# A change to a kernel

A Trainium2 kernel in Tile. Each change is traced through the code before it is run; then its result is given, and at the end why.

## The inputs

From the reference program:

~~~python
D_MODEL = 1024
BATCH = 1
SEQ = 1024
DEPTH = 1
D_MIX = D_MODEL
RET_WIDTH = D_MIX // 2
RET_HEADS = 4
RET_HEAD_DIM = RET_WIDTH // RET_HEADS
RET_CHUNK = 128
ROPE_BASE = 10000.0
SSM_WIDTH = D_MIX - RET_WIDTH
SSM_GROUP = 16
SSM_GROUPS = SSM_WIDTH // SSM_GROUP
SSM_STATE = 64
DT_MIN = 1e-3
DT_MAX = 1e-1
D_FF = 4 * D_MODEL
NORM_EPS = 1e-6
IN_COLS = 4 * RET_WIDTH + SSM_WIDTH
_first_inputs = first_inputs
CTX_LEN = 256
GRID_W = 64
D_SSM = D_MODEL
SSM_HEADDIM = 64
SSM_HEADS = D_SSM // SSM_HEADDIM
SSM_GROUPS_2 = 2
D_STATE = 128
D_CONV = 5
CHUNK = 128
D_POOL = D_MODEL
POOL_WINDOWS = (2, 4, 8, 16)
POOL_GROUP = D_POOL // len(POOL_WINDOWS)
D_MIX_2 = D_SSM + D_POOL
D_XBC = D_SSM + 2 * SSM_GROUPS_2 * D_STATE
D_IN_PROJ = D_SSM + D_XBC + 2 * SSM_HEADS + D_POOL
D_FF_2 = 4 * D_MODEL
EPS = 1e-6
IN_SPLITS = (D_SSM, D_SSM + D_XBC, D_SSM + D_XBC + 2 * SSM_HEADS)
_first_inputs_2 = second_inputs
_narrow_inputs = second_inputs
_drawn_inputs = setup_inputs
def setup_inputs(seed=0):
    out = dict(first_inputs(seed))
    for name, value in second_inputs(seed + 1).items():
        if name != "x":
            out[name + "_2"] = value
    return out
def setup_inputs(seed=0):
    import zlib
    import numpy as np
    out = dict(_drawn_inputs(seed))
    spreads = {}
    factors = {}
    for name, (base, spread) in spreads.items():
        noise = np.random.default_rng([zlib.crc32(name.encode()), seed]).standard_normal(out[name].shape)
        drawn = base * np.exp(spread * noise) if base else spread * noise
        out[name] = __import__('jax').numpy.asarray(drawn.astype(out[name].dtype))
    for name, factor in factors.items():
        out[name] = (out[name] * factor).astype(out[name].dtype)
    return out
~~~

## The kernel

This version passes the check below. Parts that the changes do not touch are left out, as marked.

~~~python
import math
from contextlib import ExitStack
import concourse.bass as bass
# ... lines 4 to 9 stand in the diff
ALU = mybir.AluOpType
MULT, ADD, SUB = ALU.mult, ALU.add, ALU.subtract
P = 128
MAGIC = float(1.5 * 2**23)
EPS = 1e-6
# ... lines 15 to 18 left out
WINDOWS = (2, 4, 8, 16)
def flat(ap):
    return ap.rearrange("p a b -> p (a b)")
class Pipe:
    def __init__(self, makers, period):
        self.makers, self.period, self.tick, self.active = list(makers), period, 0, []
    def step(self):
        if self.makers and self.tick % self.period == 0:
            self.active.append(self.makers.pop(0)())
        self.tick += 1
        self.active = [g for g in self.active if next(g, self) is not self]
    def busy(self):
        return bool(self.active or self.makers)
class Kern:
    def __init__(self, tc, ctx, A, out, dbg=None):
        self.tc, self.nc, self.A, self.out, self.dbg = tc, tc.nc, A, out, dbg or {}
# ... lines 35 to 37 left out
        self.cst = e(tc.tile_pool(name="cst", bufs=1))
        self.wp = e(tc.tile_pool(name="wp", bufs=1))
        self.ap = e(tc.tile_pool(name="act", bufs=1))
        self.dr = e(tc.tile_pool(name="dr", bufs=1, space=bass.MemoryType.DRAM))
        self.psp = e(tc.tile_pool(name="ps", bufs=1, space=bass.MemoryType.PSUM))
        nc = self.nc
        self.ident = self.const("ident", [P, P])
        self.mhalf = self.cst.tile([P, 16], F32, name="mhalf")
        nc.vector.memset(self.mhalf, -0.5)
        self.x1 = self.dr.tile([8, P, 1024], F32, name="x1d")
        self.x2 = self.dr.tile([8, P, 1024], F32, name="x2d")
        self.x3 = self.dr.tile([8, P, 1024], F32, name="x3d")
        self.hc_d = self.dr.tile([P, 8, 256], F32, name="hc_d")
        self.ada_d = self.dr.tile([8, 1024], F32, name="ada_d")
    def const(self, name, shape, pool=None):
        t = (pool or self.cst).tile(shape, F32, name="c_" + name)
        self.nc.sync.dma_start(t, self.A[name])
        return t
# ... lines 56 to 58 left out
    def row(self, src, n, pool, tag=None, bufs=1):
        t = pool.tile([P, n], F32, tag=tag or "row", name="row", bufs=bufs)
        self.nc.sync.dma_start(t, src.to_broadcast([P, n]))
        return t
    def small(self, n=1):
        return self.cst.tile([P, 16], F32, tag="small", name="small", bufs=12)[:, 0:n]
    def ps(self, tag="mm"):
        bufs = {"mm": 3, "tr": 2, "aux": 3}[tag]
        return self.psp.tile([P, 512], F32, tag=tag, name="ps_" + tag, bufs=bufs)
    def wunit(self, src):
        nc = self.nc
        raw = self.wp.tile([P, 1024], F32, tag="raw", name="raw", bufs=2)
        nc.sync.dma_start(raw, src)
        hi = self.wp.tile([P, 1024], F32R, tag="whi", name="whi", bufs=5)
        lo = self.wp.tile([P, 1024], F32R, tag="wlo", name="wlo", bufs=5)
        nc.scalar.copy(hi, raw)
        nc.vector.tensor_tensor(lo, raw, hi.bitcast(F32), SUB)
        return hi, lo
    def actT(self):
        return (self.ap.tile([P, 8, 512], F32R, tag="ah", name="ah", bufs=2),
                self.ap.tile([P, 8, 512], F32R, tag="al", name="al", bufs=2))
    def mm3(self, ps, ah, al, bh, bl, first, last):
        mm = self.nc.tensor.matmul
        mm(ps, ah, bh, start=first, stop=False)
        mm(ps, ah, bl, start=False, stop=False)
        mm(ps, al, bh, start=False, stop=last)
    def split(self, hi, lo, src):
        self.nc.scalar.copy(hi, src)
        self.nc.vector.tensor_tensor(lo, src, hi.bitcast(F32), SUB)
    def rstd(self, ss, n, out=None):
        c = ss.shape[1]
        ms = self.small(c)
        self.nc.vector.tensor_scalar(ms, ss, 1.0 / n, EPS, MULT, ADD)
        r = self.small(c) if out is None else out
        self.nc.gpsimd.tensor_tensor(r, ms, self.mhalf[:, 0:c], ALU.pow)
        return r
    def sumsq(self, src, junk):
        ss = self.small(1)
        self.nc.scalar.activation(junk, src, AF.Square, accum_out=ss)
        return ss
    def transposes(self, src, dst_hi, dst_lo, tok, k0=0, nk=8):
        nc = self.nc
        for q in range(nk // 4):
            ps = self.ps("tr").rearrange("p (a b) -> p a b", b=P)
            for j in range(4):
                c = (4 * q + j) * P
                nc.tensor.transpose(ps[:, j], src[:, c:c + P], self.ident)
            ks = slice(k0 + 4 * q, k0 + 4 * q + 4)
            self.split(dst_hi[:, ks, tok], dst_lo[:, ks, tok], ps)
    def norm_T(self, src, pool, a_row, sh_row, xT, t):
        nc = self.nc
        h = pool.tile([P, 1024], F32, tag="p4", name="nh", bufs=3)
        r = self.rstd(self.sumsq(src, h), 1024)
        nc.vector.scalar_tensor_tensor(h, src, r, a_row, MULT, MULT)
        if sh_row is not None:
            (nc.vector if t % 2 else nc.gpsimd).tensor_tensor(h, h, sh_row, ADD)
        hi, lo = xT
        self.transposes(h, hi, lo, slice(t * P, t * P + P))
    def mark(self, first):
        bb = self.nc.cur_bb.bb.instructions
        want = {E.DVE, E.Activation} if first else {E.PE}
        todo = set(want)
        for i in reversed(bb):
            if i.engine in todo:
                self.anchor[i.engine] = i.name
                todo.discard(i.engine)
                if not todo:
                    break
    def side(self, step):
        n0 = len(self.nc.cur_bb.bb.instructions)
        step()
        for i in self.nc.cur_bb.bb.instructions[n0:]:
            a = self.anchor.get(i.engine)
            if a is not None:
                self.tc.add_manual_dep(i, a, mybir.DependencyInfo(mybir.DependencyClass.NoSync,
                                                                  mybir.DependencyReason.DATA), reason="side")
    def stationary(self, unit, xT, ps, c0=0, nk=8, n=512, kk0=0):
        wh, wl = unit
        xh, xl = xT
        for kt in range(nk):
            c = slice(c0 + kt * P, c0 + kt * P + P)
            self.mm3(ps[:, 0:n], wh[:, c], wl[:, c], xh[:, kk0 + kt, 0:n], xl[:, kk0 + kt, 0:n],
                     kt == 0, kt == nk - 1)
    def moving(self, src, xTs, evac):
        units = [self.wunit(src[i]) for i in range(4)]
        for t in range(8):
            self.mark(True)
            xh, xl = xTs[t // 4]
            tok = slice((t % 4) * P, (t % 4) * P + P)
            ps = self.ps("mm")
            for kt in range(8):
                wh, wl = units[kt // 2]
                c = slice((kt % 2) * 512, (kt % 2) * 512 + 512)
                self.mm3(ps, xh[:, kt, tok], xl[:, kt, tok], wh[:, c], wl[:, c], kt == 0, kt == 7)
# ... lines 153 to 167 stand in the diff
                hh = pool.tile([P, 512], F32R, tag="hh", name="hh", bufs=4)
# ... lines 169 to 180 stand in the diff
                    for i in range(2):
                        self.mm3(ps, hid[i][0][:, ts], hid[i][1][:, ts], ws[i][0][:, ns], ws[i][1][:, ns],
                                 i == 0, i == 1)
                    a = acc[t][:, ns]
                    if b == 0:
# ... lines 186 to 193 stand in the diff
            h0 = ff1(u1, 0)
            if pend:
# ... lines 196 to 201 stand in the diff
            ff2(b, 0, h0, u2)
            if b == nb - 1:
                h1 = ff1(u1, 1)
            if side is not None:
# ... lines 206 to 211 stand in the diff
        n = x.shape[1]
        def T(nm, dt=F32):
            return pool.tile([P, n], dt, tag=tag, name="pe_" + nm, bufs=bufs)
        xc, k, r, q = T("xc"), T("k"), T("r"), T("q")
# ... lines 216 to 230 left out
        if minus1 is not None:
# ... lines 232 to 234 left out
        n, bufs = b.shape[1], NP2
# ... lines 236 to 261 left out
    def cmul(self, eng, outr, outi, ar, ai, br, bi, t):
        eng.tensor_tensor(outr, ar, br, MULT)
        eng.tensor_tensor(t, ai, bi, MULT)
        eng.tensor_tensor(outr, outr, t, SUB)
        eng.tensor_tensor(outi, ar, bi, MULT)
        eng.tensor_tensor(t, ai, br, MULT)
        eng.tensor_tensor(outi, outi, t, ADD)
    def prenorm1(self, xTs):
        with self.tc.tile_pool(name="p0", bufs=1, reuse_waits="tile") as p0:
            g = None
            for t in range(8):
                x = p0.tile([P, 1024], F32, tag="x", name="x", bufs=4)
                self.nc.sync.dma_start(x, self.A["x"][t])
                if g is None:
                    g = self.row(self.A["norm_mix_pre"], 1024, p0)
                self.norm_T(x, p0, g, None, xTs[t // 4], t % 4)
    def s5_params(self, p):
        nc, v = self.nc, self.nc.vector
        A = self.A
# ... lines 281 to 286 left out
        sgn = self.const("sgn", [P, 1], p)
# ... lines 288 to 298 left out
        self.psincos(p, flat(ang), sn, cs, cm1)
# ... lines 300 to 344 left out
        v.tensor_scalar(flat(lrs), flat(pw), sgn, None, MULT)
        v.tensor_scalar(flat(lin), flat(pi), -1.0, None, MULT)
        sns = T("sns", 256).rearrange("p (m g) -> p m g", g=32)
        v.tensor_scalar(flat(sns), flat(sn), sgn, None, MULT)
        tabs = []
        for nm, n, first in (("j", 16, 1), ("i", 8, 5)):
# ... lines 351 to 356 left out
            while m < n:
# ... lines 358 to 362 left out
            tabs.append((c, s))
        self.s5 = dict(R=R, mr=mr, mi=mi, lrs=lrs, lin=lin, tabs=tabs)
    def s5_part(self, p, e, U_d, Y_d):
        nc, v, g = self.nc, self.nc.vector, self.nc.gpsimd
        A, s5 = self.A, self.s5
        gs = slice(4 * e, 4 * e + 4)
# ... lines 369 to 378 left out
        def combine(out, x, y, tr, ti, n):
            sh = [P, 4, n, 16]
            bx, by = (z.unsqueeze(2).to_broadcast(sh) for z in (x, y))
# ... lines 382 to 384 left out
            v.tensor_tensor(out, bx, br, MULT)
# ... lines 386 to 388 left out
        CL = p.tile([P, 4, 9, 16], F32, tag="p4", name="s5cl", bufs=4)
# ... lines 390 to 394 left out
        ps = quads("tr")
# ... lines 396 to 399 left out
        ps = quads("aux")
# ... lines 401 to 422 left out
        ps = quads("aux")
# ... lines 424 to 443 left out
        yield
# ... lines 445 to 450 left out
        yield
        ps = quads("aux")
# ... lines 453 to 458 left out
        yield
        nc.sync.dma_start(Y_d[:, gs, :], Y)
    def retention_chunk(self, p, n, q, k, v, st, yr, sg_d):
# ... lines 462 to 465 left out
        for src, dst in ((k, kT), (q, qT)):
            ps = b3(self.ps("tr"))
            for h in range(NH):
                nc.tensor.transpose(ps[:, h], src[:, h], self.ident)
            nc.scalar.copy(dst, ps)
        sg = T("sg")
        nc.sync.dma_start(flat(sg), sg_d[n])
        yield
        ps = b3(self.ps("aux"))
# ... lines 475 to 491 left out
        yield
# ... lines 493 to 527 left out
    def block1_mix(self, xTs, mixTs):
        nc, d, g = self.nc, self.nc.vector, self.nc.gpsimd
        A = self.A
# ... lines 531 to 533 left out
        with self.tc.tile_pool(name="pa", bufs=1, reuse_waits="tile") as p:
            self.triu = self.const("triu", [P, P], p)
            units = [self.wunit(A["w_u"][ct]) for ct in range(4)]
            uTs = [p.tile([P, 8, P], F32, tag="p4", name="uT", bufs=4) for ct in range(4)]
            ud = U_d.rearrange("(s c) g n -> s c g n", c=16)
            for h in range(2):
                for ct in range(4):
                    ps = self.ps("mm")
                    self.stationary(units[ct], xTs[h], ps)
# ... lines 543 to 548 left out
            st = dict(cos=self.const("cos", [P, 8, 64], p), sin=self.const("sin", [P, 8, 64], p),
                      gC=self.const("gC", [P, NH], p), xi=self.const("xi", [P, NH], p),
                      xi2=self.const("xi2", [P, NH], p), vs=self.const("vs", [P, NH], p),
                      gain=self.row(A["ret_gn_gain"], 512, p).rearrange("p (h c) -> p h c", h=NH), R=None)
            self.s5_params(p)
            self.s5_d = self.const("s5_d", [P, 32], p)
            s5 = Pipe([lambda e=e: self.s5_part(p, e, U_d, Y_d) for e in range(8)], 3)
            ret = Pipe([], 1)
            vt, kt, yr = {}, {}, {}
            def step():
                ret.step()
                s5.step()
# ... lines 561 to 564 left out
            def ek(t, ps):
                kt[t] = self.rope(p, ps, t, st)
            def eq(t, ps):
                q = self.rope(p, ps, t, st)
                ret.makers.append(lambda: self.retention_chunk(p, t, q, kt.pop(t), vt.pop(t), st, yr, sg_d))
# ... lines 570 to 573 left out
            for src, evac in (("w_gate", eg), ("w_v", ev), ("w_k", ek), ("w_q", eq)):
                for _ in self.moving(A[src], xTs, evac):
                    self.side(step)
            while s5.busy() or ret.busy():
                self.side(step)
            mixTs += [self.actT(), self.actT()]
            for t in range(8):
                hi, lo = mixTs[t // 4]
                self.transposes(flat(yr[t]), hi, lo, slice((t % 4) * P, (t % 4) * P + P), 0, 4)
            yT = [[], []]
            yd = Y_d.rearrange("(t c) g n -> c t g n", c=16)
            for ct in range(4):
                raw = p.tile([P, 8, P], F32, tag="p4", name="yraw", bufs=4)
                for gl in range(8):
                    nc.sync.dma_start(raw[gl * 16:gl * 16 + 16], yd[:, :, ct * 8 + gl])
                for h in range(2):
                    hi = p.tile([P, 512], F32R, tag="p2", bufs=NP2, name="yhi")
                    lo = p.tile([P, 512], F32R, tag="p2", bufs=NP2, name="ylo")
                    src = raw[:, :, 64 * h:64 * h + 64]
                    v8 = lambda z: z.rearrange("p (n t) -> p t n", t=8)
                    nc.scalar.copy(v8(hi), src)
                    d.tensor_tensor(v8(lo), src, v8(hi).bitcast(F32), SUB)
                    yT[h].append((hi, lo))
            units = [self.wunit(A["w_glu"][ct]) for ct in range(4)]
            for h in range(2):
                for ct, (wh, wl) in enumerate(units):
                    pa, pb = self.ps("mm"), self.ps("mm")
                    for ps, o in ((pb, 4), (pa, 0)):
                        for kt_ in range(4):
                            c = slice((o + kt_) * P, (o + kt_) * P + P)
                            self.mm3(ps, wh[:, c], wl[:, c], yT[h][kt_][0], yT[h][kt_][1], kt_ == 0, kt_ == 3)
                    sg = p.tile([P, 512], F32, tag="p2", bufs=NP2, name="glu")
                    nc.scalar.activation(sg, pb, AF.Sigmoid)
# ... lines 607 to 613 stand in the diff
            def f(t, ps):
                if n == 0:
# ... lines 616 to 642 stand in the diff
        cols = []
        for nm in ("c_col", "cc_col"):
            raw = self.const(nm, [P, 8])
            c = self.cst.tile([P, 8], F32, name="s" + nm)
# ... lines 647 to 668 stand in the diff
                nc.sync.dma_start(b, A["b_ada"][:, jn * 512:jn * 512 + 512])
                v.tensor_tensor(b, ps[0:1], b, ADD)
                if j in gains:
                    g = p.tile([P, 512], F32, tag="r", name="ag", bufs=2)[0:1]
                    nc.sync.dma_start(g, A[gains[j]][:, ns])
                    if j in (1, 4):
                        v.scalar_tensor_tensor(b, b, 1.0, g, ADD, MULT)
# ... lines 676 to 688 stand in the diff
            yield
            for q in range(2):
                ps = self.ps("tr").rearrange("p (a b) -> p a b", b=P)
                for i in range(4):
# ... lines 693 to 697 left out
            yield
    def conv_stage(self, pc, xTs):
        nc, d, g = self.nc, self.nc.vector, self.nc.gpsimd
        A = self.A
        self.xs_d = self.dr.tile([10, P, 1024], F32, name="xs_d")
# ... lines 703 to 708 stand in the diff
            for q in range(2):
                raw = p.tile([P, 4, 256], F32, tag="hcr", name="hcr", bufs=2)
                nc.sync.dma_start(raw, self.hc_d[:, 4 * q:4 * q + 4])
                self.split(hc[0][:, 4 * q:4 * q + 4], hc[1][:, 4 * q:4 * q + 4], raw)
            W = 1286
            post = Pipe([], 1)
            for group in ((12, 8, 9), (0, 1, 2), (3, 4, 5), (6, 7, 10), (11,)):
                units, xps = {}, {}
                for u in group:
                    units[u] = self.wunit(A["w_xbc"][u])
                    xps[u] = xp = p.tile([P, W], F32, tag="xp", name="xp", bufs=4)
                    for c in (0, 258, 1284):
                        g.memset(xp[:, c:c + 2], 0.0)
                    if u in (10, 11):
                        g.memset(xp[:, 2:258], 0.0)
                for xT, n, c0 in ((xTs[0], 512, 260), (hc, 256, 2), (xTs[1], 512, 772)):
                    for u in group:
                        if n == 256 and u in (10, 11):
                            continue
                        self.mark(True)
                        ps = self.ps("mm")
                        self.stationary(units[u], xT, ps, n=n)
                        self.mark(False)
                        nc.scalar.copy(xps[u][:, c0:c0 + n], ps[:, 0:n])
                        if c0 == 772:
                            post.makers.append(lambda u=u, xp=xps[u]: self.conv_unit(pc, p, u, xp, cw, cb))
                        self.side(post.step)
            while post.busy():
                self.side(post.step)
    def conv_unit(self, pc, p, u, xp, cw, cb):
        nc, d = self.nc, self.nc.vector
        if u == 12:
            yield from self.dt_stage(pc, p, xp)
            return
        y = p.tile([P, 1286], F32, tag="cy", name="cy", bufs=3)[:, 0:1282]
        d.tensor_scalar(y, xp[:, 0:1282], cw[:, u, 0:1], cb[:, u:u + 1], MULT, ADD)
        for k in range(1, 5):
            d.scalar_tensor_tensor(y, xp[:, k:k + 1282], cw[:, u, k:k + 1], y, MULT, ADD)
        nc.scalar.activation(y, y, AF.Silu)
        yield
        yield
        if u >= 8:
            nc.sync.dma_start(self.bcT_d[u - 8], y[:, 258:1282])
        if u < 10:
            tok = p.tile([P, 10, P], F32, tag="ctok", name="ctok", bufs=2)
            for q, (a, b) in enumerate(((0, 4), (4, 8), (8, 10))):
# ... lines 755 to 759 left out
            yield
            dst = self.xs_d[:, :, u * P:u * P + P] if u < 8 else self.B_d[:, :, (u - 8) * P:(u - 7) * P]
            nc.sync.dma_start(dst.rearrange("t p c -> p t c"), tok)
    def dt_stage(self, pc, p, dtT):
        nc, d, g = self.nc, self.nc.vector, self.nc.gpsimd
        A = self.A
# ... lines 766 to 768 left out
        ps = self.ps("tr")
# ... lines 770 to 773 left out
        yield
        bias = self.row(A["dt_bias"], 32, p, "dtb")
# ... lines 776 to 790 left out
        d.tensor_tensor(flat(dt), q, m, ADD)
        al = self.row(A["a_log"], 32, p, "alog")
        a = p.tile([P, 32], F32, name="aneg")
        self.pexp(p, al, a, None, "dtt", 10)
# ... lines 795 to 801 stand in the diff
        h3 = lambda ps, i: ps[:, 160 * i:160 * i + 160].rearrange("p (c h) -> p c h", h=16)
        cs, la, ex, w, dec = ([None, None] for _ in range(5))
        for i in range(2):
            r = p.tile([P, 10, 16], F32, tag="dAi", name="dAi", bufs=2)
            g.tensor_scalar(r, t3(dA)[:, :, 16 * i:16 * i + 16], 1.0, 0.0, MULT, ADD)
            nc.tensor.matmul(pc_[:, 160 * i:160 * i + 160], self.triu2 if i == 0 else tril, flat(r), start=True, stop=True)
            nc.tensor.matmul(pl[:, 160 * i:160 * i + 160], ones, flat(r), start=True, stop=True)
# ... lines 809 to 816 left out
        yield
        for i in range(2):
            pt = self.ps("tr")
            nc.tensor.transpose(pt[:, 0:P], flat(cs[i][:, 2:10]), self.ident)
            rt = p.tile([P, P], F32, tag="acsT", name="acsT", bufs=2)
            nc.scalar.copy(rt, pt[:, 0:P])
# ... lines 823 to 826 left out
    def ssd_parts(self, p):
# ... lines 828 to 831 left out
        def T(nm):
            return p.tile([P, 1024], F32, tag="p4", name="sd" + nm, bufs=NP4)
        st = self.sst = {"F": None, "B": None}
        order = [("F", 0), ("F", 1), ("B", 1), ("B", 0)] + [("B", c + 2) for c in range(7, -1, -1)]
        dsk = self.row(self.A["d_skip"], 16, p, "dsk")
        def load(ci):
            xs = p.tile([P, 1024], F32, tag="xs", name="xs", bufs=2)
            nc.sync.dma_start(xs, self.xs_d[ci])
            B = p.tile([P, 256], F32, tag="Bt", name="Bt", bufs=3)
            nc.sync.dma_start(B, self.B_d[ci])
            return xs, B
        def state_part(k, ci):
# ... lines 844 to 846 left out
            if k == "B" and ci == 2:
                yield
                nc.sync.dma_start(self.sb_d[0], st["B"])
                return
            xs, B = load(ci)
            xw = T("xw")
            g.tensor_tensor(h64(xw), h64(xs), hb(S["w"][i][:, ci]), MULT)
            yield
# ... lines 855 to 857 left out
            yield
        def fwd(c, gr):
            ci = c + 2
            hs, gs = slice(gr * 8, gr * 8 + 8), slice(gr * 512, gr * 512 + 512)
            sh = [P, 8, P]
            if gr == 0:
                xs, B = load(ci)
# ... lines 865 to 870 left out
                self.cur[c] = xs, B, bcT, sBin, y, CB, coef
            xs, B, bcT, sBin, y, CB, coef = self.cur[c]
            rows = []
            for i in range(2):
                r = p.tile([P, 8, P], F32, tag="rows", name="rows", bufs=3)
                k0 = c * 16 + gr * 8
                nc.sync.dma_start(flat(r), self.rows_d[i].rearrange("k t -> (k t)").unsqueeze(0)[
                    :, k0 * P:(k0 + 8) * P].to_broadcast([P, 1024]))
                rows.append(r)
            En = T("E").rearrange("p (h t) -> p h t", h=8)
            D = T("D").rearrange("p (h t) -> p h t", h=8)
            g.tensor_tensor(En, rows[0], S["cs"][0][:, ci, hs].unsqueeze(2).to_broadcast(sh), SUB)
            for h in range(8):
                hh = gr * 8 + h
                nc.scalar.activation(D[:, h], self.triu2, AF.Identity, bias=S["dt"][:, ci, 16 + hh:17 + hh],
                                     scale=S["dd"][:, ci, hh:hh + 1])
            yield
            if gr == 0:
# ... lines 889 to 899 left out
                g.tensor_tensor(h64(y), h64(xs), hb(coef), MULT)
                xw = self.xws[c] = T("xw")
                g.tensor_tensor(h64(xw), h64(xs), hb(S["w"][0][:, ci]), MULT)
            for h in range(8):
                hh = gr * 8 + h
                d.scalar_tensor_tensor(En[:, h], rows[1][:, h], S["cs"][1][:, ci, hh:hh + 1], En[:, h], SUB, ALU.min)
            nc.scalar.activation(En, En, AF.Exp)
            yield
            d.tensor_tensor(En, En, CB[:, gr:gr + 1].to_broadcast(sh), MULT)
            d.tensor_tensor(En, En, D, MULT)
            for i, s in ((0, st["F"]), (1, sBin)):
                po = self.ps("aux")
                nc.tensor.matmul(po, bcT[:, 2 + gr], s[:, gs], start=True, stop=True)
                for h in range(8):
                    hh = gr * 8 + h
                    hc = slice(hh * 64, hh * 64 + 64)
                    d.scalar_tensor_tensor(y[:, hc], po[:, h * 64:h * 64 + 64], S["ex"][i][:, ci, hh:hh + 1], y[:, hc],
                                           MULT, ADD)
            yield
            py = self.ps("aux")
            for h in range(8):
                hh = gr * 8 + h
                nc.tensor.matmul(py[:, h * 64:h * 64 + 64], En[:, h], xs[:, hh * 64:hh * 64 + 64],
                                 start=True, stop=True)
            d.tensor_tensor(y[:, gs], y[:, gs], py, ADD)
            if gr == 1:
                if c < 7:
                    self.advance(p, "F", ci, self.xws[c], B)
                yield
# ... lines 929 to 932 left out
    def advance(self, p, k, ci, xw, B):
# ... lines 934 to 936 left out
        n = p.tile([P, 1024], F32, tag="p4", name="sds", bufs=NP4)
        if s is not None:
            g.tensor_tensor(h64(n), h64(s), self.ssd["dec"][i][:, ci].unsqueeze(2).to_broadcast([P, 16, 64]), MULT)
        for gr in range(2):
# ... lines 941 to 943 left out
            if s is None:
# ... lines 945 to 948 left out
    def block2_mix(self, xTs, yTs):
        nc, d, g = self.nc, self.nc.vector, self.nc.gpsimd
        A = self.A
# ... lines 952 to 956 left out
        with self.tc.tile_pool(name="pc", bufs=1, reuse_waits="tile") as pc:
            self.triu2 = self.const("triu", [P, P], pc)
            self.conv_stage(pc, xTs)
            with self.tc.tile_pool(name="sd", bufs=1, reuse_waits="tile") as p:
                w_row = self.row(A["ssm_norm_w"], 1024, p, "wrow")
                states, fwd = self.ssd_parts(p)
                ssd = Pipe(states + fwd, 1)
# ... lines 964 to 967 left out
                def ez1(t, ps):
                    y = p.tile([P, 1024], F32, tag="p4", name="yg", bufs=NP4)
                    nc.sync.dma_start(y, self.y_d[t])
                    z = p.tile([P, 1024], F32, tag="p4", name="z1", bufs=NP4)
# ... lines 972 to 978 left out
                    r = self.rstd(ss, 512)
                    for i in range(2):
                        c = slice(512 * i, 512 * i + 512)
# ... lines 982 to 985 left out
                def step():
                    n[0] += 1
                    want = n[0] * NSTEP // 24
                    while n[1] < want:
                        ssd.step()
                        n[1] += 1
                NSTEP = len(ssd.makers) + 4
                for _ in self.moving(A["w_z"][0], xTs, ez0):
                    self.side(step)
                for c0 in (0, 4):
                    units = [self.wunit(A["w_u2"][ct]) for ct in range(c0, c0 + 4)]
                    for h in range(2):
                        for i in range(4):
                            self.mark(True)
                            ps = self.ps("mm")
                            self.stationary(units[i], xTs[h], ps)
                            self.mark(False)
# ... lines 1003 to 1005 left out
                            self.side(step)
                while ssd.busy():
                    self.side(ssd.step)
                for t, _ in enumerate(self.moving(A["w_z"][1], xTs, ez1)):
                    if t % 4 == 3:
                        yTs.append(self.actT())
                        for i in range(t - 3, t + 1):
                            self.transposes(y2.pop(i), *yTs[-1], slice((i % 4) * P, (i % 4) * P + P))
# ... lines 1014 to 1027 stand in the diff
                nc.scalar.copy(c[:, :, hw:64 + hw], u)
                r = bx[1][:, 0:(16 + w) * 64].rearrange("p (r x) -> p r x", x=64)
                g.memset(r[:, 0:hw], 0.0)
                g.memset(r[:, 16 + hw:16 + w], 0.0)
                n, s = 64 + w, 1
                while s < w:
# ... lines 1034 to 1036 left out
                    eng.tensor_tensor(o, c[:, :, 0:k], c[:, :, s:s + k], ADD)
                    s *= 2
                n, s = 16 + w, 1
                while s < w:
                    n -= s
                    k = 16 if 2 * s == w else n
                    eng.tensor_tensor(r[:, 0:k], r[:, 0:k], r[:, s:s + k], ADD)
                    s *= 2
                m = r[:, 0:16]
                rc3 = rc.rearrange("p (r x) -> p r x", x=64)
                eng.tensor_tensor(m, m, rc3, MULT)
                eng.tensor_tensor(u, m, u, SUB)
                for h in range(2):
                    hi = p.tile([P, 512], F32R, tag="dh", name="dh", bufs=8)
                    lo = p.tile([P, 512], F32R, tag="dl", name="dl", bufs=8)
                    self.split(hi, lo, flat(u)[:, h * 512:h * 512 + 512])
                    self.dpool[gi, kt, h] = (hi, lo)
            yield
    def pool_mm(self, p, h, pmT, psc, units):
        nc, d = self.nc, self.nc.vector
        hi, lo = pmT
        for gi in range(4):
            wh, wl = units[gi // 2]
            for dt_ in range(2):
                ps = self.ps("mm")
                for kt in range(2):
                    c0 = (gi % 2) * 512 + kt * 256 + dt_ * P
                    c = slice(c0, c0 + P)
                    xh, xl = self.dpool[gi, kt, h]
                    self.mm3(ps, wh[:, c], wl[:, c], xh, xl, kt == 0, kt == 1)
                k = gi * 2 + dt_
                nc.scalar.activation(hi[:, k], ps, AF.Copy, scale=psc[:, k:k + 1])
                d.scalar_tensor_tensor(lo[:, k], ps, psc[:, k:k + 1], hi[:, k].bitcast(F32), MULT, SUB)
    def out_y(self, yTs, pmTs):
        nc = self.nc
        A = self.A
        self.part_d = self.dr.tile([8, P, 1024], F32, name="part_d")
        with self.tc.tile_pool(name="py", bufs=1, reuse_waits="tile") as p:
            psc = self.const("pool_scale", [P, 8], p)
            prep = self.pool_prep(p)
            def evac(n):
                def f(t, ps):
                    o = p.tile([P, 512], F32, tag="po", name="po", bufs=2)
                    nc.scalar.copy(o, ps)
# ... lines 1081 to 1088 stand in the diff
                if t % 4 == 3:
                    units = [self.wunit(A["w_pool"][i]) for i in range(2)]
                    pmTs.append(self.actT())
# ... lines 1092 to 1146 stand in the diff
    return np.ascontiguousarray(w.reshape(k // P, P, n // P, P).transpose(2, 1, 0, 3)).reshape(n // P, P, k)
def _moving(w):
    import numpy as np
    k, n = w.shape
    a = w.reshape(k // 256, 2, P, n // 512, 512).transpose(3, 0, 2, 1, 4)
    return np.ascontiguousarray(a).reshape(n // 512, k // 256, P, 1024)
def prepare(I):
    import numpy as np
    I = {k: np.asarray(v) for k, v in I.items()}
# ... lines 1156 to 1160 left out
    R["triu"] = np.triu(np.ones((P, P), f))
    R["tril"] = np.tril(np.ones((P, P), f))
    R["sgn"] = np.concatenate([np.ones((64, 1), f), -np.ones((64, 1), f)])
    for n in ("norm_mix_pre", "norm_mix_post", "ret_gn_gain", "norm_mlp_pre", "norm_mlp_post"):
        R[n] = I[n]
    w = I["w_in"][0]
    for i, n in enumerate(("w_q", "w_k", "w_v", "w_gate")):
# ... lines 1168 to 1191 left out
    R["w_out"] = _moving(I["w_out"][0])
    R["w_ff1"] = _stationary(I["w_ff1"][0])
    R["w_ff2"] = I["w_ff2"][0].reshape(32, P, 1024)
# ... lines 1195 to 1215 left out
    rc = []
    for wd in WINDOWS:
        cnt = lambda n: (np.clip(np.arange(n) + wd // 2, 0, n) - np.clip(np.arange(n) - wd // 2, 0, n)).astype(np.float64)
        rc.append((1.0 / np.outer(cnt(16), cnt(64))).astype(f).reshape(-1))
    R["rcnt"] = np.stack(rc)
    wo = I["w_out_2"][0]
    R["w_o2y"], R["w_o2p"] = _moving(wo[:1024]), _moving(wo[1024:])
    R["w_mlp1"] = _stationary(I["w_mlp1_2"][0])
    R["w_mlp2"] = I["w_mlp2_2"][0].reshape(32, P, 1024)
    return {k: cc(v) for k, v in R.items()}
def kernel(**inputs):
    import concourse.bacc as bacc
    from concourse.bass_utils import run_bass_kernel_spmd
    arrays = prepare(inputs)
    nc = bacc.Bacc("TRN2", target_bir_lowering=False, num_devices=1)
    A = {k: nc.dram_tensor("in_" + k, v.shape, mybir.dt.from_np(v.dtype), kind="ExternalInput").ap()
         for k, v in arrays.items()}
# ... lines 1233 to 1238 left out
~~~

## The check

Each version is built for the chip and then run in the instruction-level simulator with its race detector on. The run must end, and the outputs must be finite and agree with the reference within bounds. A version can fail by a data race, a semaphore race, a deadlock, NaN or inf, wrong values, a read of memory that it has not written, or a refusal by the build. The simulator fills memory that was never written with NaN and refuses most reads of bytes that still belong to an earlier tile. Tile gives a tile its slot at its first write; tiles of one tag take their slots in the order in which the code first writes them, while other ready work may be reordered; a deadlock over slots is found when the kernel is built. The race detector takes semaphore waits and drains, with what follows from them, as order. Queue order serves between TensorE's matmuls and transposes, except in the row-tile case below; on another engine it does not order a compute instruction's write after an earlier compute instruction's read, whatever the distance. It also counts as data races, when nothing orders them, two engines on one PSUM bank and 32-partition quadrant, reads included; two matmuls from different row tiles of one tiling mode into one bank and quadrant; and two Pool instructions in which different Q7 cores both read or both write the same 16 partitions, the cores being counted from each operand's start partition. A wait on an engine's compute instruction covers its earlier compute instructions. Most reads of SBUF or PSUM bytes last written under another tensor's name are refused, padding included.

## Change 1, to the kernel above

~~~diff
--- before.py
+++ after.py
@@ -4,6 +4,7 @@
 import concourse.tile as tile
 from concourse import mybir
 F32 = mybir.dt.float32
+BF16 = mybir.dt.bfloat16
 F32R = mybir.dt.float32r
 I32 = mybir.dt.int32
 AF = mybir.ActivationFunctionType
@@ -153,15 +154,17 @@
             self.mark(False)
             evac(t, ps)
             yield
-    def ffn(self, xTs, w1, w2, pool, finish, side=None):
+    def ffn(self, xTs, w1, w2, pool, finish, fin, side=None):
         nc = self.nc
         acc = [None] * 8
         nb = 16
         def ff1(units, h):
             out = []
             for u in units:
+                self.mark(True)
                 ps = self.ps("mm")
                 self.stationary(u, xTs[h], ps)
+                self.mark(False)
                 r = pool.tile([P, 512], F32, tag="r", name="r", bufs=2)
                 nc.scalar.activation(r, ps, AF.Relu)
                 nc.gpsimd.tensor_tensor(r, r, r, MULT)
@@ -169,12 +172,16 @@
                 hl = pool.tile([P, 512], F32R, tag="hl", name="hl", bufs=4)
                 self.split(hh, hl, r)
                 out.append((hh, hl))
+                if fin.busy():
+                    self.side(fin.step)
+                    self.side(fin.step)
             return out
         def ff2(b, h, hid, ws):
             for t in range(4 * h, 4 * h + 4):
                 if b == 0:
                     acc[t] = pool.tile([P, 1024], F32, tag=f"acc{t}", name=f"acc{t}", bufs=1)
                 ts = slice((t % 4) * P, (t % 4) * P + P)
+                self.mark(True)
                 for n in range(2):
                     ns = slice(n * 512, n * 512 + 512)
                     ps = self.ps("aux" if n else "mm")
@@ -186,8 +193,11 @@
                         nc.vector.tensor_copy(a, ps)
                     else:
                         nc.vector.tensor_tensor(a, a, ps, ADD)
+                self.mark(False)
                 if b == nb - 1:
-                    finish(t, acc[t])
+                    fin.makers.append(lambda: finish(t, acc[t]))
+                if fin.busy():
+                    self.side(fin.step)
         pend = None
         for b in range(nb):
             u1 = [self.wunit(w1[2 * b + i]) for i in range(2)]
@@ -196,6 +206,8 @@
                 ff2(b - 1, 1, *pend)
             if side is not None:
                 next(side, None)
+            while b == 0 and fin.busy():
+                self.side(fin.step)
             if b < nb - 1:
                 h1 = ff1(u1, 1)
             u2 = [self.wunit(w2[2 * b + i]) for i in range(2)]
@@ -206,6 +218,8 @@
                 next(side, None)
             pend = (h1, u2)
         ff2(nb - 1, 1, *pend)
+        while fin.busy():
+            fin.step()
     def pexp(self, pool, x, out, minus1=None, tag="p2", bufs=None):
         bufs = bufs or NP2
         v = self.nc.vector
@@ -607,7 +621,7 @@
                     d.tensor_tensor(sg, sg, pa, MULT)
                     hi, lo = mixTs[h]
                     self.split(hi[:, 4 + ct], lo[:, 4 + ct], sg)
-    def out_proj(self, pool, blocks, mixTs, partial, finish):
+    def out_proj(self, pool, blocks, mixTs, partial, finish, fin):
         nc = self.nc
         acc = {}
         def evac(n):
@@ -616,27 +630,53 @@
                     acc[t] = pool.tile([P, 1024], F32, tag=f"acc{t}", name=f"acc{t}", bufs=1)
                 a = acc[t][:, n * 512:n * 512 + 512]
                 if partial is not None:
-                    pt = pool.tile([P, 512], F32, tag="part", name="part", bufs=2)
+                    pt = pool.tile([P, 512], F32, tag="r", name="part", bufs=2)
                     nc.sync.dma_start(pt, partial[t][:, n * 512:n * 512 + 512])
                     nc.vector.tensor_tensor(a, ps, pt, ADD)
                 else:
                     nc.vector.tensor_copy(a, ps)
                 if n == 1:
-                    finish(t, acc[t])
+                    fin.makers.append(lambda: finish(t, acc[t]))
             return f
         for n in range(2):
-            yield from self.moving(blocks[n], mixTs, evac(n))
-    def residual(self, pool, t, acc, g_row, x_src, x_dst):
-        nc = self.nc
-        x = pool.tile([P, 1024], F32, tag="xin", name="xin", bufs=2)
+            for _ in self.moving(blocks[n], mixTs, evac(n)):
+                self.side(fin.step)
+                self.side(fin.step)
+    def finish(self, pool, t, acc, g_row, x_src, x_dst, norm=None):
+        nc, d, g = self.nc, self.nc.vector, self.nc.gpsimd
+        x = pool.tile([P, 1024], F32, tag="xin", name="xin", bufs=4)
         nc.sync.dma_start(x, x_src[t])
-        j = pool.tile([P, 1024], F32, tag="p4", name="rj", bufs=3)
-        r = self.rstd(self.sumsq(acc, j), 1024)
-        nc.vector.scalar_tensor_tensor(acc, acc, r, g_row, MULT, MULT)
-        nc.gpsimd.tensor_tensor(x, x, acc, ADD)
-        if x_dst is not None:
-            nc.sync.dma_start(x_dst[t], x)
-        return x
+        junk = lambda: pool.tile([P, 1024], BF16, tag="araw", name="junk", bufs=2)
+        r = self.rstd(self.sumsq(acc, junk()), 1024)
+        yield
+        d.scalar_tensor_tensor(acc, acc, r, g_row(), MULT, MULT)
+        g.tensor_tensor(x, x, acc, ADD)
+        yield
+        nc.sync.dma_start(x_dst[t], x)
+        if norm is None:
+            return
+        a_row, sh_row, xT = norm
+        r = self.rstd(self.sumsq(x, junk()), 1024)
+        yield
+        j = pool.tile([P, 1024], F32, tag="p4", name="nh", bufs=2)
+        d.scalar_tensor_tensor(j, x, r, a_row(), MULT, MULT)
+        if sh_row is not None:
+            (d if t % 2 else g).tensor_tensor(j, j, sh_row(), ADD)
+        yield
+        self.transposes(j, *xT(t // 4), slice((t % 4) * P, (t % 4) * P + P))
+    def lazy(self, src, pool):
+        box = []
+        def get():
+            if not box:
+                box.append(self.row(src, 1024, pool, "rowt", 3))
+            return box[0]
+        return get
+    def lazy_act(self, out):
+        def get(h):
+            while len(out) <= h:
+                out.append(self.actT())
+            return out[h]
+        return get
     def ada(self, p):
         nc, v = self.nc, self.nc.vector
         A = self.A
@@ -647,22 +687,22 @@
             nc.scalar.activation(c, raw, AF.Silu)
             cols.append(c)
         gains = {1: "pre_mix_g", 2: "post_mix_g", 4: "pre_mlp_g", 5: "post_mlp_g"}
-        for jn in range(12):
+        jobs = [(jn, cols[0], jn // 2) for jn in range(12)]
+        jobs[4:4] = [(jn, cols[1], 6 + jn // 2) for jn in range(4)]
+        for jn, c, r in jobs:
             j, n = jn // 2, jn % 2
             ns = slice(n * 512, n * 512 + 512)
-            todo = [(cols[0], j)] + ([(cols[1], 6 + j)] if j < 2 else [])
-            accs = [p.tile([P, 512], F32, tag="aacc", name="aacc", bufs=2) for _ in todo]
+            acc = p.tile([P, 512], F32, tag="aacc", name="aacc", bufs=1)
             for kt in range(8):
                 w = p.tile([P, 512], F32, tag="araw", name="araw", bufs=2)
                 nc.sync.dma_start(w, A["w_ada"][kt * P:kt * P + P, jn * 512:jn * 512 + 512])
-                for (c, _), acc in zip(todo, accs):
-                    if kt == 0:
-                        v.tensor_scalar(acc, w, c[:, 0:1], None, MULT)
-                    else:
-                        v.scalar_tensor_tensor(acc, w, c[:, kt:kt + 1], acc, MULT, ADD)
-                if kt in (3, 7):
+                if kt == 0:
+                    v.tensor_scalar(acc, w, c[:, 0:1], None, MULT)
+                else:
+                    v.scalar_tensor_tensor(acc, w, c[:, kt:kt + 1], acc, MULT, ADD)
+                if kt == 3:
                     yield
-            for (_, r), acc in zip(todo, accs):
+            if True:
                 ps = self.ps("tr")
                 nc.tensor.matmul(ps[0:1], self.ones[:, 0:1], acc, start=True, stop=True)
                 b = p.tile([P, 512], F32, tag="r", name="ab", bufs=2)[0:1]
@@ -676,13 +716,14 @@
                     else:
                         v.tensor_tensor(b, b, g, MULT)
                 nc.sync.dma_start(self.ada_d[r:r + 1, ns], b)
-        yield
+            if jn % 2:
+                yield
         for t in range(2):
-            x = p.tile([P, 1024], F32, tag="xin", name="cx", bufs=2)
+            x = p.tile([P, 1024], F32, tag="xin", name="cx", bufs=4)
             nc.sync.dma_start(x, A["ctx"][t])
             a_row = self.row(self.ada_d[7:8], 1024, p, "rowt", 3)
             s_row = self.row(self.ada_d[6:7], 1024, p, "rowt", 3)
-            h = p.tile([P, 1024], F32, tag="p4", name="ch", bufs=3)
+            h = p.tile([P, 1024], F32, tag="p4", name="ch", bufs=2)
             r = self.rstd(self.sumsq(x, h), 1024)
             v.scalar_tensor_tensor(h, x, r, a_row, MULT, MULT)
             v.tensor_tensor(h, h, s_row, ADD)
@@ -703,6 +744,7 @@
         self.B_d = self.dr.tile([10, P, 256], F32, name="B_d")
         self.bcT_d = self.dr.tile([4, P, 1024], F32, name="bcT_d")
         with self.tc.tile_pool(name="cv", bufs=1, reuse_waits="tile") as p:
+            p.tile([P, 1286], F32, tag="xp", name="xp", bufs=4)
             cw = self.const("conv_w", [P, 12, 5], p)
             cb = self.const("conv_b", [P, 12], p)
             hc = (p.tile([P, 8, 256], F32R, name="hch"), p.tile([P, 8, 256], F32R, name="hcl"))
@@ -795,7 +837,8 @@
         dA = T("dA")
         d.scalar_tensor_tensor(t3(dA), dt, -1.0, a.unsqueeze(1).to_broadcast([P, 10, 32]), MULT, MULT)
         S = self.ssd = dict(dt=dt)
-        tril, ones = self.const("tril", [P, P], p), self.ones
+        tril, ones = self.const("tril", [P, P], p), p.tile([P, P], F32, name="ones2")
+        g.memset(ones, 1.0)
         pc_, pl = self.ps("aux"), self.ps("aux")
         yield
         yield
@@ -1014,14 +1057,14 @@
     def pool_prep(self, p):
         nc, d, g = self.nc, self.nc.vector, self.nc.gpsimd
         self.dpool = {}
-        for gi, w in enumerate(WINDOWS):
+        for gi, w in reversed(list(enumerate(WINDOWS))):
             rc = self.row(self.A["rcnt"][gi:gi + 1], 1024, p, "rc", 2)
             for kt in range(2):
                 u = p.tile([P, 16, 64], F32, tag="bu", name="bu", bufs=2)
                 nc.sync.dma_start(flat(u), self.u_d[gi * 2 + kt])
                 hw = w // 2
-                eng = [d, g][kt]
-                bx = [p.tile([P, 2048], F32, tag="bx", name="bx", bufs=3) for _ in range(2)]
+                eng = g if (gi, kt) in ((3, 1), (1, 1)) else d
+                bx = [p.tile([P, 2048], F32, tag="bx", name="bx", bufs=4) for _ in range(2)]
                 c = bx[0][:, 0:16 * (64 + w)].rearrange("p (r x) -> p r x", x=64 + w)
                 g.memset(c[:, :, 0:hw], 0.0)
                 g.memset(c[:, :, 64 + hw:64 + w], 0.0)
@@ -1081,8 +1124,7 @@
                     nc.sync.dma_start(self.part_d[t][:, n * 512:n * 512 + 512], o)
                 return f
             for t, _ in enumerate(self.moving(A["w_o2y"][0], yTs, evac(0))):
-                if t % 2:
-                    next(prep, None)
+                self.side(lambda: next(prep, None))
             for _ in prep:
                 pass
             for t, _ in enumerate(self.moving(A["w_o2y"][1], yTs, evac(1))):
@@ -1092,55 +1134,44 @@
                     self.pool_mm(p, t // 4, pmTs[-1], psc, units)
     def run(self):
         nc, tc, A = self.nc, self.tc, self.A
-        self.ones = self.cst.tile([P, P], F32, name="ones")
+        self.ones = self.cst.tile([P, 1], F32, name="ones")
         nc.vector.memset(self.ones, 1.0)
         xTs = [self.actT(), self.actT()]
         self.prenorm1(xTs)
         mixTs = []
         self.block1_mix(xTs, mixTs)
-        hTs = []
+        hTs, cTs, yTs, pmTs, mTs = [], [], [], [], []
         with tc.tile_pool(name="pb", bufs=1, reuse_waits="tile") as pb:
-            g_post = self.row(A["norm_mix_post"], 1024, pb, "rowt", 3)
-            g_pre = self.row(A["norm_mlp_pre"], 1024, pb, "rowt", 3)
-            def fin_mix(t, acc):
-                if t % 4 == 0:
-                    hTs.append(self.actT())
-                x = self.residual(pb, t, acc, g_post, A["x"], self.x1)
-                self.norm_T(x, pb, g_pre, None, hTs[t // 4], t % 4)
-            for _ in self.out_proj(pb, [A["w_out"][0], A["w_out"][1]], mixTs, None, fin_mix):
-                pass
-            cTs, rows = [], {}
-            def fin_ffn(t, acc):
-                if not rows:
-                    rows["g"] = self.row(A["norm_mlp_post"], 1024, pb, "rowt", 3)
-                    rows["a"] = self.row(self.ada_d[1:2], 1024, pb, "rowt", 3)
-                    rows["s"] = self.row(self.ada_d[0:1], 1024, pb, "rowt", 3)
-                if t % 4 == 0:
-                    cTs.append(self.actT())
-                x = self.residual(pb, t, acc, rows["g"], self.x1, self.x2)
-                self.norm_T(x, pb, rows["a"], rows["s"], cTs[t // 4], t % 4)
-            self.ffn(hTs, A["w_ff1"], A["w_ff2"], pb, fin_ffn, self.ada(pb))
-        yTs, pmTs, mTs = [], [], []
+            self.early_tags(pb, True)
+            fin = Pipe([], 1)
+            g_post, g_pre = self.lazy(A["norm_mix_post"], pb), self.lazy(A["norm_mlp_pre"], pb)
+            to = self.lazy_act(hTs)
+            self.out_proj(pb, A["w_out"], mixTs, None,
+                          lambda t, acc: self.finish(pb, t, acc, g_post, A["x"], self.x1, (g_pre, None, to)), fin)
+            to(1)
+            g_post2 = self.lazy(A["norm_mlp_post"], pb)
+            a1, s1 = self.lazy(self.ada_d[1:2], pb), self.lazy(self.ada_d[0:1], pb)
+            to2 = self.lazy_act(cTs)
+            self.ffn(hTs, A["w_ff1"], A["w_ff2"], pb,
+                     lambda t, acc: self.finish(pb, t, acc, g_post2, self.x1, self.x2, (a1, s1, to2)),
+                     fin, self.ada(pb))
         self.block2_mix(cTs, yTs)
         self.out_y(yTs, pmTs)
         with tc.tile_pool(name="pd", bufs=1, reuse_waits="tile") as pd:
-            g1 = self.row(self.ada_d[2:3], 1024, pd, "rowt", 3)
-            a2 = self.row(self.ada_d[4:5], 1024, pd, "rowt", 3)
-            s2 = self.row(self.ada_d[3:4], 1024, pd, "rowt", 3)
-            def fin_mix2(t, acc):
-                if t % 4 == 0:
-                    mTs.append(self.actT())
-                x = self.residual(pd, t, acc, g1, self.x2, self.x3)
-                self.norm_T(x, pd, a2, s2, mTs[t // 4], t % 4)
-            for _ in self.out_proj(pd, [A["w_o2p"][0], A["w_o2p"][1]], pmTs, self.part_d, fin_mix2):
-                pass
-            rows = {}
-            def fin_out(t, acc):
-                if not rows:
-                    rows["g"] = self.row(self.ada_d[5:6], 1024, pd, "rowt", 3)
-                x = self.residual(pd, t, acc, rows["g"], self.x3, None)
-                nc.sync.dma_start(self.out[t], x)
-            self.ffn(mTs, A["w_mlp1"], A["w_mlp2"], pd, fin_out)
+            self.early_tags(pd, False)
+            fin = Pipe([], 1)
+            g1, a2, s2 = (self.lazy(self.ada_d[i:i + 1], pd) for i in (2, 4, 3))
+            to = self.lazy_act(mTs)
+            self.out_proj(pd, A["w_o2p"], pmTs, self.part_d,
+                          lambda t, acc: self.finish(pd, t, acc, g1, self.x2, self.x3, (a2, s2, to)), fin)
+            to(1)
+            g2 = self.lazy(self.ada_d[5:6], pd)
+            self.ffn(mTs, A["w_mlp1"], A["w_mlp2"], pd,
+                     lambda t, acc: self.finish(pd, t, acc, g2, self.x3, self.out), fin)
+    def early_tags(self, p, ada):
+        for tag, dt, n in (("hh", F32R, 4), ("hl", F32R, 4), ("r", F32, 2)) + (
+                (("araw", F32, 2), ("aacc", F32, 1)) if ada else ()):
+            p.tile([P, 512], dt, tag=tag, name=tag, bufs=n)
 def _stationary(w):
     import numpy as np
     k, n = w.shape
~~~

### Trace

1. The diff, hunk by hunk.
- `BF16` is added.
- `ffn` takes a Pipe `fin`; `ff1` and `ff2` gain `mark` calls and `fin.step` calls.
- `ff2` replaces `finish(t, acc[t])` by `fin.makers.append(lambda: finish(t, acc[t]))`.
- `ffn` drains `fin` at `b == 0` after `ff1(u1, 0)`, and again at its end.
- `out_proj` is no longer a generator; `part` moves to tag "r"; `finish` is queued on `fin`, two steps per trip.
- `residual` becomes the generator `finish`: "xin" 4 slots, bf16 junk on "araw" (2), `j` on "p4" (2). `lazy` ("rowt", 3) and `lazy_act` ("ah"/"al", 2) are new.
- `ada`: 16 jobs, "aacc" 1 slot, new yields; "xin" 4, "p4" 2.
- `conv_stage`: an unwritten "xp" tile.
- `dt_stage`: its own `ones2`, set by GpSimd.
- `pool_prep`: windows reversed, engines reassigned, "bx" 4.
- `out_y`: `prep` advances on every trip.
- `run`: `self.ones` is [P, 1]; lazy rows; `early_tags`.

2. Which `t` does the lambda of `out_proj` see? It sits in `f(t, ps)`, so each call has its own `t`. Each of the eight makers keeps its tile, and this closes.

3. Timing of `fin` in `out_proj`. Period 1: each step pops at most one maker and advances every active generator. With `norm`, `finish` has four yields and ends on its fifth `next`. Trip t appends the maker, then steps twice. Tile 0 ends at step 5 (trip 2); tile 3 is popped at step 7 and ends at step 11 (trip 5); tile 7 is popped at step 15 and has two `next` calls done at step 16. Tile 6 (popped at 13) has four. So tiles 6 and 7 remain. `ff1(u1, 0)` reads `xTs[0]`, which is complete, and steps four more times. `while b == 0 and fin.busy()` stands before `h1 = ff1(u1, 1)`, so `xTs[1]` is fully written in trace order before it is read.

4. Slots of `hTs`. `hTs[0]` is first written at step 5, in trip 2 of the last `moving`, and takes an "ah" slot. Both slots hold `mixTs`; `mixTs[0]` is last read in trip 3. Do the transposes block TensorE ahead of trip 3? The `side` edge only places them after the marked matmul, and other ready work may be reordered, so the matmuls of trip 3 can go first. They need a "mm" slot and weights already loaded, neither dependent on the stalled split. No cycle is established, though the case rests on reordering.

5. Which `t` does the lambda of `ff2` see? `t` is the variable of `for t in range(4 * h, 4 * h + 4)` in `ff2`, and the lambda reads it when the maker is called, not when it is made. The call is `self.makers.pop(0)()` in `Pipe.step`. The step comes straight after the append: `if fin.busy(): self.side(fin.step)`. The binding is right only if the queue holds no older maker at that point.

6. Run `ff2(15, 0, ...)`. `fin` has been empty since `b == 0`. For t = 0 the maker is appended, `busy()` is true, `tick % 1 == 0`, and the maker is popped and called with t = 0. `finish(...)` evaluates `t` and `acc[t]` as arguments at once. For t = 1, 2, 3 the queue again holds one entry, popped in the same trip. `ff2(15, 1, ...)` does the same for t = 4 to 7. The late binding never bites.

7. Overlap in `ffn`. One step per trip keeps up to four generators in flight. "xin" is written at `next` 1 and last read at `next` 4: tiles 0 to 3 fill the 4 slots. After `ff2(15, 0)`, `h1 = ff1(u1, 1)` gives four steps, which finish tiles 0 to 3. For tiles 4 to 7 the final `while` drains. "p4": `j` is written at `next` 4 and read at `next` 5, two live at most. "small": each `next` 1 or 3 takes three tiles, at most six per step, with `r` read on the next step; 12 slots cover that.

8. `cTs[0]` takes the slot of `hTs[0]`, last read by `ff1(u1, 0)` at b = 15. Its first write is tile 0's fifth `next`, inside `ff1(u1, 1)`. `cTs[1]` is first written in the final drain, after `hTs[1]` is done. Both slots are free in time.

9. "rowt", 3 slots, in `pb`. First writes in order: `g_post`, `g_pre` (both finished at b = 0), four rows of `ada`, then `g_post2`, `a1`, `s1`. In `pd`: `g1`, `a2`, `s2`, all finished at b = 0, then `g2`. Three live at most.

10. Does `ada` finish in time? Yields: 16 at `kt == 3`, plus one for each odd `jn`, 6 + 2 = 8, giving 24. `ffn` calls `next(side, None)` twice per b, 32 calls. Calls 25 onward run the context part; two yields per t are printed, so four calls suffice for the printed lines, and lines 693 to 697 are left out. Calls 25 to 28 fall at b = 12 and 13, before `g_post2` at b = 15. Rows 0 to 7 of `ada_d` are each written for both halves: jobs 0 to 11 give rows 0 to 5, the inserted jobs rows 6 and 7. `j in gains` follows `jn`, so row 7 gets the gain of j = 1 as before.

11. Shared tags. `junk` is [P, 1024] bf16, 2 KiB, the size of the fp32 "araw" tile; it is only written, by ScalarE with an fp32 `accum_out`, and never read. The first `ada` call at b = 0 follows the junk writes of tiles 6 and 7 in code order, which release at once. "aacc" lives across the `kt == 3` yield, with one user. `b` and `g` take both "r" slots but are released within one segment; `part` on "r" is read straight away. Whether the builder objects to a bf16 main output beside an accumulator, the Trainium skill does not say; the sum itself is fp32.

12. `ones`. `ada` reads `self.ones[:, 0:1]`, legal on [P, 1]. `ones2` is memset in SBUF by GpSimd, then read by TensorE, with the wait drawn by Tile. Other users of `self.ones` would be in left-out lines.

13. Unwritten tiles in `early_tags` and "xp". A tile gets its slot at its first write, so these take none; their `bufs` match the later calls (4, 4, 2, 2, 1; xp 4).

14. `pool_prep`. `dpool` is keyed by `gi`, so order is free; 16 "dh" tiles against `bufs=8` looks short: 4 × 2 × 2 = 16 entries. The h = 0 entries alone number 8, and h = 1 entries are interleaved with them. That count is in unchanged passing code, so line 1050 to 1053's `bufs=8` over 16 writes needs resolving: the weight of `pool_mm` reads comes only after all of `prep`. The tile sizes and pool lines around it give no printed answer, but tags "dh" and "dl" are untouched and the reversal keeps the same 16 writes before the same reads.

15. Space. `pb`: xin +8 KiB, p4 −4, aacc −2, net +2; `cst` shrinks by about 0.5 KiB. `pd`: +8, −4, −4 (part), +4 (araw), net +4. `py`: +8 KiB. The totals cannot be formed.

16. Weighing. The riskiest new access is the late-bound lambda in `ff2`, closed by the `fin.step` that follows the append. The remaining risks are a slot deadlock from the `side` edges (step 4) and space. Neither is shown, so the forecast is a pass.

Verdict before the run: it passes the check (chance of passing: 62 in 100).

### Result

The version deadlocked.

~~~text
DeadlockException: Deadlock detected!
Tile bu_14055 (needed by I-14056, InstDMACopy from kernel.py::1064) is waiting for a slot of tag 'bu' (without tag= or offset=, a tile's tag is its name) of pool 'py' (bufs=2); all of that tag's slots are held by bu_13979, bu_14002.
Tile whi_14353 (needed by I-14355, InstTensorCopy from kernel.py::75) is waiting for a slot of tag 'whi' (without tag= or offset=, a tile's tag is its name) of pool 'wp' (bufs=5); all of that tag's slots are held by whi_14211, whi_14217, whi_14223, whi_14229, whi_14347.
Tile dh_13994 (needed by I-13996, InstTensorCopy from kernel.py::87) is waiting for a slot of tag 'dh' (without tag= or offset=, a tile's tag is its name) of pool 'py' (bufs=8); all of that tag's slots are held by dh_13834, dh_13838, dh_13861, dh_13865, dh_13916, dh_13920, dh_13941, dh_13945.
Tile raw_14549 (needed by I-14550, InstDMACopy from kernel.py::72) is waiting for a slot of tag 'raw' (without tag= or offset=, a tile's tag is its name) of pool 'wp' (bufs=2); all of that tag's slots are held by raw_14351, raw_14543.
If the tiles on a line above must be live at the same time, raise bufs= for their tag or give some of them another tag.
  line 1265, in kernel: with tile.TileContext(nc) as tc:
~~~

## Why change 1 failed

Another version passed the same check. Against the failing version:

~~~diff
--- before.py
+++ after.py
@@ -1058,9 +1058,9 @@
         nc, d, g = self.nc, self.nc.vector, self.nc.gpsimd
         self.dpool = {}
         for gi, w in reversed(list(enumerate(WINDOWS))):
-            rc = self.row(self.A["rcnt"][gi:gi + 1], 1024, p, "rc", 2)
+            rc = self.row(self.A["rcnt"][gi:gi + 1], 1024, p, "rc", 1)
             for kt in range(2):
-                u = p.tile([P, 16, 64], F32, tag="bu", name="bu", bufs=2)
+                u = p.tile([P, 16, 64], F32, tag="bu", name="bu", bufs=8)
                 nc.sync.dma_start(flat(u), self.u_d[gi * 2 + kt])
                 hw = w // 2
                 eng = g if (gi, kt) in ((3, 1), (1, 1)) else d
@@ -1089,24 +1089,24 @@
                 rc3 = rc.rearrange("p (r x) -> p r x", x=64)
                 eng.tensor_tensor(m, m, rc3, MULT)
                 eng.tensor_tensor(u, m, u, SUB)
-                for h in range(2):
-                    hi = p.tile([P, 512], F32R, tag="dh", name="dh", bufs=8)
-                    lo = p.tile([P, 512], F32R, tag="dl", name="dl", bufs=8)
-                    self.split(hi, lo, flat(u)[:, h * 512:h * 512 + 512])
-                    self.dpool[gi, kt, h] = (hi, lo)
-            yield
+                self.dpool[gi, kt] = flat(u)
+                yield
     def pool_mm(self, p, h, pmT, psc, units):
         nc, d = self.nc, self.nc.vector
         hi, lo = pmT
         for gi in range(4):
+            xs = []
+            for kt in range(2):
+                xs.append((p.tile([P, 512], F32R, tag="dh", name="dh", bufs=4),
+                           p.tile([P, 512], F32R, tag="dl", name="dl", bufs=4)))
+                self.split(*xs[kt], self.dpool[gi, kt][:, h * 512:h * 512 + 512])
             wh, wl = units[gi // 2]
             for dt_ in range(2):
                 ps = self.ps("mm")
                 for kt in range(2):
                     c0 = (gi % 2) * 512 + kt * 256 + dt_ * P
                     c = slice(c0, c0 + P)
-                    xh, xl = self.dpool[gi, kt, h]
-                    self.mm3(ps, wh[:, c], wl[:, c], xh, xl, kt == 0, kt == 1)
+                    self.mm3(ps, wh[:, c], wl[:, c], *xs[kt], kt == 0, kt == 1)
                 k = gi * 2 + dt_
                 nc.scalar.activation(hi[:, k], ps, AF.Copy, scale=psc[:, k:k + 1])
                 d.scalar_tensor_tensor(lo[:, k], ps, psc[:, k:k + 1], hi[:, k].bitcast(F32), MULT, SUB)
~~~

`pool_prep` writes 4 × 2 × 2 = 16 "dh" tiles into `bufs=8`. The check states the deciding rule: tiles of one tag are first written in code order.

With `reversed(list(enumerate(WINDOWS)))` the first eight belong to `gi` 3 and 2. `pool_mm` still runs `for gi in range(4)`, so its first "mm" tile needs `self.dpool[0, 0, 0]`, the thirteenth. The readers of the eight holders write later "mm" tiles, so nothing is released and the ninth, likely `dh_13994`, waits for ever. The rest likely follows: both "bu" slots hold `gi` 1, and `whi_14353`, the second `w_pool` unit, needs the first released by `gi` 0 and 1.

In the original kernel, the `gi` were written in the order in which they are read. At h = 0, `gi` 0 and 1 free four slots and `gi` 2 two more. The `kt == 0` matmuls of both `dt_` can then free `dpool[3, 0, 0]` for `dpool[3, 1, 0]` (worked by hand).

The repair keeps all eight `u` ("bu", `bufs=8`) and splits in `pool_mm`, two tiles per `gi` in four slots, just before their readers. This cures the cycle. The repair on a chip is not run.

On a chip. The build stops while the instructions are being ordered, so no program exists and nothing reaches a chip.

The trace in hindsight. Step 14 reached the place and closed it wrongly. It opened with "`dpool` is keyed by `gi`, so order is free", which holds for values but not for slots. It counted 16 tiles against 8 slots, then ended on "the reversal keeps the same 16 writes before the same reads". That is code order only: with 8 slots, reads must run between the writes, so which tiles come first decides.

"No printed answer" is false. The `h` loop with `bufs=8`, the reversed loop and `for gi in range(4)` with `self.ps("mm")` are all printed. Listing the first eight holders (`gi` 3 and 2) against the first tile read (`gi` 0) shows the cycle.

Step 16 placed the deadlock risk at step 4's `side` edges and named the `ff2` lambda as riskiest. The message names neither, and the passing version keeps both. The counts of steps 3, 7, 10 and 15 stand on recount.

To carry over. When a change reorders a producer loop whose tag has fewer slots than tiles, list the tiles that fill the slots first and check that their readers can run before the consumer needs a tile that has no slot yet.
